# A change to a kernel

A Trainium2 kernel in raw Bass. Each change is traced through the code before it is run; then its result is given, and at the end why.

## The inputs

From the reference program:

~~~python
D_MODEL = 1024
BATCH = 1
SEQ = 512
DEPTH = 2
N_META = 16
N_EVEN = (DEPTH + 1) // 2
N_ODD = DEPTH // 2
S5_WIDTH = D_MODEL // 2
S5_GROUP = 16
S5_GROUPS = S5_WIDTH // S5_GROUP
S5_STATE = 64
S5_DT_MIN = 0.001
S5_DT_MAX = 0.1
SB_HEAD_DIM = 64
SB_WIDTH = D_MODEL // 2
SB_HEADS = SB_WIDTH // SB_HEAD_DIM
SB_BLOCK = 128
HG_WIDTH = D_MODEL
HG_DK = 128
HG_HEADS = HG_WIDTH // HG_DK
HG_DV = HG_WIDTH // HG_HEADS
HG_CHUNK = 64
D_FF = 4 * D_MODEL
IN_AB = S5_WIDTH + 3 * SB_WIDTH
IN_C = 4 * HG_WIDTH
ALPHA = (2.0 * DEPTH) ** 0.25
BETA = (8.0 * DEPTH) ** -0.25
LN_EPS = 1e-5
RMS_EPS = 1e-6
kernel_name = 'hybrid_s5_stickbreak_hgrn2_deepnorm_meta'
~~~

The reference program's inputs, by name, type and shape:

~~~text
x: float32 [1, 512, 1024]
meta: float32 [16, 1024]
w_in_ab: float32 [1, 1024, 2048]
s5_lam_re: float32 [1, 32, 64]
s5_lam_im: float32 [1, 32, 64]
s5_log_dt: float32 [1, 32]
s5_b_re: float32 [1, 32, 64, 16]
s5_b_im: float32 [1, 32, 64, 16]
s5_c_re: float32 [1, 32, 16, 64]
s5_c_im: float32 [1, 32, 16, 64]
s5_d: float32 [1, 32, 16]
s5_w_glu: float32 [1, 512, 512]
s5_b_glu: float32 [1, 512]
w_out_ab: float32 [1, 1024, 1024]
w_in_c: float32 [1, 1024, 4096]
hgrn_gamma: float32 [2, 1024]
hgrn_norm_g: float32 [1, 1024]
w_out_c: float32 [1, 1024, 1024]
ln_mix_g: float32 [2, 1024]
ln_mix_b: float32 [2, 1024]
mlp_w_up: float32 [2, 1024, 4096]
mlp_b_up: float32 [2, 4096]
mlp_w_down: float32 [2, 4096, 1024]
mlp_b_down: float32 [2, 1024]
ln_mlp_g: float32 [2, 1024]
ln_mlp_b: float32 [2, 1024]
~~~

## The kernel

This version passes the check below. Parts that the changes do not touch are left out, as marked.

~~~python
from contextlib import ExitStack
import concourse.bass as bass
from concourse import mybir
ALU = mybir.AluOpType
ACT = mybir.ActivationFunctionType
F32 = mybir.dt.float32
F32R = mybir.dt.float32r
I32 = mybir.dt.int32
P = 128
D = 1024
KC = D // P
SEQ, NMETA = 512, 16
L = SEQ + NMETA
LH = L // 2
LPAD = 640
LEAD = 112
# ... lines 17 to 22 left out
NBLK = 5
NPAIR = 4
# ... lines 25 to 34 left out
    for name, slots, tiles in [
        ("uqk", 6, 12), ("v", 2, 2 * NBLK), ("glu", 1, 4), ("out_ab", 4, 8),
        ("up00", 8, 16), ("down00", 8, 8), ("up01", 8, 16), ("down01", 8, 8),
        *layer1, ("g", 4, 8), ("out_c", 4, 8),
        ("up10", 8, 16), ("down10", 8, 8), ("up11", 8, 16), ("down11", 8, 8),
    ]:
# ... lines 41 to 52 left out
    for name, (_, _, _, tiles) in STAGES.items():
# ... lines 54 to 56 left out
            table.append((by, count[by]))
    return table
# ... lines 59 to 64 stand in the diff
    def step(self, ins):
        ins.then_inc(self.sem, 1)
        self.count += 1
    def settle(self):
        self.eng.wait_ge(self.sem, self.count)
def trunk(nc, x, meta, w_in_ab, s5_lam_re, s5_lam_im, s5_log_dt, s5_b_re, s5_b_im, s5_c_re, s5_c_im,
          s5_d, s5_w_glu, s5_b_glu, w_out_ab, w_in_c, hgrn_gamma, hgrn_norm_g, w_out_c,
          ln_mix_g, ln_mix_b, mlp_w_up, mlp_b_up, mlp_w_down, mlp_b_down, ln_mlp_g, ln_mlp_b, out):
    with ExitStack() as ctx:
        def sb(name, shape, dt=F32, where=ctx):
            return where.enter_context(nc.sbuf_tensor(name, shape, dt))
        def sem(name):
            return ctx.enter_context(nc.semaphore(name))
# ... lines 78 to 86 left out
        hh = sb("hh", [P, KC, LEAD + L], F32R)[:, :, LEAD:]
        hl = sb("hl", [P, KC, LEAD + L], F32R)[:, :, LEAD:]
# ... lines 89 to 96 left out
        ident = sb("ident", [P, P])
# ... lines 98 to 103 left out
        uqk = sb("uqk", [P, 12, L], F32, m0)
        v0 = sb("v0", [P, NBLK, 512], F32, m0)
# ... lines 106 to 120 left out
        meta_tok = sb("meta_tok", [NMETA, D], F32, m0x)
# ... lines 122 to 124 left out
        vq = sb("vq", [P, 4, 4, NCH], F32, m0a)
        m0a.close()
# ... lines 127 to 140 stand in the diff
        def carve(src, at, shape):
            n = 1
# ... lines 143 to 146 left out
        ga, ge = tmq[:, 0, :], tmq[:, 1, :]
# ... lines 148 to 158 left out
        on = kd
# ... lines 160 to 167 left out
        same = sb("same", [P, P], F32, m1)
# ... lines 169 to 176 left out
        m2.close()
        m3 = ExitStack()
# ... lines 179 to 191 stand in the diff
            b = 2 * ((STAGES[name][2] + t) % 2)
            return pb[:, b, :] if name in TOK else pb[:, b:b + 2, 0:LH]
        def halves(ap):
            return ap.rearrange("p (a c) -> p a c", a=2)
        def cols(name, ap):
            return ap[:, NMETA:L] if name in TOK else halves(ap)
# ... lines 198 to 211 left out
        consts = sem("consts")
        att_consts = sem("att_consts")
# ... lines 214 to 220 left out
        mix_ready = sem("mix_ready")
# ... lines 222 to 256 left out
        s5_y = sem("s5_y")
        ge_in = sem("ge_in")
        ge_gate = sem("ge_gate")
        ge_step = sem("ge_step")
# ... lines 261 to 275 stand in the diff
        hmask = sem("hmask")
        f_ln = sem("f_ln")
# ... lines 278 to 392 left out
        def _(pool):
            def low(c):
                if c < NSLOTS:
                    pool.wait_ge(w_hi, c + 1)
                    pool.tensor_tensor(wl[:, c % RING, :], raw[:, c % RING, :],
                                       wh[:, c % RING, :].bitcast(F32), ALU.subtract).then_inc(w_lo, 1)
# ... lines 399 to 402 left out
            def lows_ln(n):
# ... lines 404 to 420 left out
                if n < 3:
                    for m in range(KC):
                        pool.wait_ge(ln_out, 8 * n + m + 1)
                        pool.wait_ge(ln_hi, 8 * n + m + 1)
                        pool.tensor_tensor(flat(name, hl[:, m, :]), flat(name, h[:, m, :]),
                                           flat(name, hh[:, m, :].bitcast(F32)), ALU.subtract).then_inc(ready, 1)
            pool.memset(ident[:, :], 0.0).then_inc(consts, 1)
            pool.wait_ge(consts, 1)
# ... lines 429 to 448 stand in the diff
                pool.wait_ge(bt_turned, q)
# ... lines 450 to 454 left out
                decays(pool, q)
# ... lines 456 to 472 stand in the diff
                pool.wait_ge(ge_step, i * 5 + 1)
                pool.tensor_scalar(ga[:, :], ga[:, :], 0.044715, 1.0, ALU.mult, ALU.add).then_inc(ge_step, 1)
                pool.wait_ge(ge_step, i * 5 + 2)
                pool.tensor_tensor(ga[:, :], ga[:, :], y, ALU.mult).then_inc(ge_step, 1)
                pool.wait_ge(ge_step, i * 5 + 3)
                pool.tensor_scalar(ga[:, :], ga[:, :], -GATE_MAX / 1.5957691216057308, None, ALU.max).then_inc(ge_in, 1)
                pool.wait_ge(ge_gate, i + 1)
                pool.tensor_tensor(y, y, ge[:, :], ALU.mult).then_inc(ge_step, 1)
                pool.wait_ge(ge_step, i * 5 + 4)
                pool.tensor_copy(hh[:, i, :], y).then_inc(ge_step, 1)
                pool.wait_ge(ge_step, i * 5 + 5)
                pool.tensor_tensor(hl[:, i, :], y, hh[:, i, :].bitcast(F32), ALU.subtract).then_inc(y_ready, 1)
# ... lines 485 to 490 left out
            pool.affine_select(out=same[:, :], in_=same[:, :], compare_op=ALU.is_ge, fill=0.0,
                               base=0, pattern=[[1, P]], channel_multiplier=-1).then_inc(consts, 1)
# ... lines 493 to 495 left out
            def out_low(i):
                pool.wait_ge(mix_hi, 4 + i + 1)
                pool.tensor_tensor(ml[:, i, 16:L], (bc, lf)[i % 2][:, 16:L], mh[:, i, 16:L].bitcast(F32),
                                   ALU.subtract).then_inc(mix_ready, 1)
# ... lines 500 to 507 left out
                lows(name)
# ... lines 509 to 515 stand in the diff
                lh, ll = wh[:, c % RING, w0:w0 + P], wl[:, c % RING, w0:w0 + P]
# ... lines 517 to 525 left out
            def run(name, rh, rl, ready_=None, order=None, cols_=256, kcs=KC, first=0, between=None):
                s0, slots, t0, tiles = STAGES[name]
                per = tiles // slots
                for j in range(first, slots):
                    arrived(s0 + j)
                    for k in range(per):
                        t = j * per + k
                        if t0 + t >= 2:
                            pe.wait_ge(*free_bank(name, t))
                        for n, kc in enumerate(order or range(kcs)):
                            if j == 0 and k == 0 and ready_:
                                pe.wait_ge(*ready_(n))
                            mm = products(name, t, s0 + j, kc * cols_ + k * P, rh[:, kc, :], rl[:, kc, :], n == 0, n == kcs - 1)
                            if between and n < kcs - 1:
                                between(t, n)
                        mm.then_inc(tile_done, 1)
                        if between:
                            between(t, kcs - 1)
# ... lines 544 to 561 left out
            def run_tok(name, starts, pieces=None):
                s0, slots, t0, _ = STAGES[name]
                per = len(starts)
                for j in range(slots):
                    c = s0 + j
                    arrived(c)
                    for k, (a, rows) in enumerate(starts):
                        pe.wait_ge(*free_bank(name, j * per + k))
                        o = pb[0:rows, 2 * ((t0 + j * per + k) % 2), 0:256]
                        for kc in range(KC):
                            w = slice(kc * 256, (kc + 1) * 256)
                            pe.matmul(o, hh[:, kc, a:a + rows], wh[:, c % RING, w], start=kc == 0, stop=False)
                            pe.matmul(o, hh[:, kc, a:a + rows], wl[:, c % RING, w], start=False, stop=False)
                            mm = pe.matmul(o, hl[:, kc, a:a + rows], wh[:, c % RING, w], start=False, stop=kc == KC - 1)
                        mm.then_inc(tile_done, 1)
                        if pieces:
                            pieces(k)
# ... lines 579 to 610 left out
            pe.wait_ge(consts, 3)
            pe.wait_ge(x_in, 32)
            for kc in range(KC):
# ... lines 614 to 619 left out
                for t in range(4):
                    o = pb[:, b, NMETA + t * P:NMETA + (t + 1) * P] if t < 3 else pb[:, b + 1, 0:P]
                    mm = pe.transpose(o, x_tok[:, t, kc * P:(kc + 1) * P], ident[:, :])
                mm.then_inc(xt_done, 1)
            pe.wait_ge(rows_in, 16 * NROWS)
            pe.wait_ge(rows_set, 2)
# ... lines 626 to 632 stand in the diff
                for q in range(4):
# ... lines 634 to 640 stand in the diff
                if q:
                    pe.wait_ge(kt_copied, q)
                for ri in range(2):
                    for p in range(4):
                        mm = pe.transpose(pb[:, 4 + ri, p * P:(p + 1) * P],
                                          bt[:, ri, p].rearrange("p a b -> p (a b)"), ident[:, :])
                mm.then_inc(bt_turned, 1)
            def outputs(q):
                pe.wait_ge(ss_ready, q + 1)
                pe.wait_ge(kt_copied, q + 1)
                if 0 < q < 3:
                    pe.wait_ge(s5_y, q + FREE)
                for p in range(4):
                    o = pb[:, y_bank(q) + p // 2, (p % 2) * NCH:(p % 2 + 1) * NCH]
                    pe.matmul(o, kt[:, q % 2, p].rearrange("p a b -> p (a b)"), uj[q % 3][:, p, :],
                              start=p % 2 == 0, stop=False, skip_group_check=True)
                    for ri in range(2):
                        mm = pe.matmul(o, cm[:, q % 2, ri, p, 1:5].rearrange("p a b -> p (a b)"),
                                       ss[:, q % 2, ri, p, 0:NCH],
                                       start=False, stop=(p % 2 == 1 and ri == 1), skip_group_check=True)
                mm.then_inc(y_done, 1)
            turn_b(0)
            for q in range(4):
# ... lines 664 to 673 left out
                for p in range(4):
                    for ri in range(2):
                        mm = pe.matmul(pb[:, 4, p * P:(p + 1) * P], b0r[:, ri, p].rearrange("p a b -> p (a b)"),
                                       cm[:, q % 2, ri, p, 0:CH].rearrange("p a b -> p (a b)"),
                                       start=(p == 0 and ri == 0), stop=(p == 3 and ri == 1), skip_group_check=True)
                mm.then_inc(kern_done, 1)
                if q:
                    outputs(q - 1)
# ... lines 682 to 761 stand in the diff
            layer_norm(1)
# ... lines 763 to 777 left out
            def chunk_sums(i):
                vc = slice(i * P, (i + 1) * P)
                pe.wait_ge(kdt_ready, i * 2 + 2)
                pe.wait_ge(*emptied(f"i{i // 2}", NBLK - 1))
# ... lines 782 to 803 left out
            def pair(p):
                a, b = 2 * p - 2, 2 * p - 1
                def in_f(t, n):
                    if p and n == KC - 1:
                        chunk_sums(a) if t == 0 else head_output(a)
                def in_q(t, n):
                    if p and t == 0 and n == 3:
                        mean_squares(a)
                    if p and n == KC - 1:
                        keys(b) if t == 0 else chunk_sums(b)
                def in_i(k):
                    if p and k == 1:
                        head_output(b)
                    if p and k == 3:
                        mean_squares(b)
                if p == 0:
# ... lines 820 to 826 stand in the diff
                run_tok(f"i{p}", [(0, NMETA)] + [(NMETA + t * P, P) for t in range(4)], in_i)
# ... lines 828 to 845 left out
            for kc in range(KC):
                pe.wait_ge(mix_ready, 4 + kc + 1)
# ... lines 848 to 868 left out
        def _(act):
# ... lines 870 to 872 left out
            def high(c):
                if c < NSLOTS:
                    act.wait_ge(w_in[c % RING], 16 * (c // RING + 1))
                    act.activation(wh[:, c % RING, :], raw[:, c % RING, :], ACT.Copy).then_inc(w_hi, 1)
            def run(name, empty):
                s0, slots, t0, tiles = STAGES[name]
                per = tiles // slots
                for t in range(tiles):
                    act.wait_ge(tile_done, t0 + t + 1)
                    empty(t, dense(name, t), (t0 + t) % 2).then_inc(emptied_by["act"], 1)
                    if (t + 1) % per == 0:
                        high(s0 + t // per + 2)
# ... lines 885 to 895 left out
                (72, 80, hgrn_norm_g.rearrange("l (k c) -> (l k) c", c=P)),
# ... lines 897 to 903 stand in the diff
                if kc == 3:
# ... lines 905 to 907 left out
            act.activation(pt[:, 0, :], cols_b[:, 96:112], ACT.Exp).then_inc(par_act, 1)
            act.wait_ge(par_dve, 2)
            act.activation(pt[:, 3, :], pt[:, 1, :], ACT.Exp).then_inc(par_act, 1)
            act.activation(lbp[:, 3, :], lbp[:, 1, :], ACT.Exp).then_inc(par_act, 1)
            act.activation(lbp[:, 4, :], lbp[:, 2, :], ACT.Exp).then_inc(par_act, 1)
            act.wait_ge(par_dve, 3)
            act.activation(pt[:, 6, :], pt[:, 5, :], ACT.Sin).then_inc(par_act, 1)
            act.activation(pt[:, 7, :], pt[:, 5, :], ACT.Sin, scale=0.5).then_inc(par_act, 1)
# ... lines 916 to 918 left out
            def to_tok(dst, rows=lambda k: P):
                def empty(t, o, par):
                    j, k = divmod(t, NBLK)
                    n = rows(k)
                    return act.activation(dst[0:n, k, j * 256:(j + 1) * 256], pb[0:n, 2 * par, 0:256], ACT.Copy)
                return empty
            run("uqk", to_uqk)
            def u_rows(q):
                for p in range(4):
                    ut = uqk[32 * p:32 * p + 32, q, :].rearrange("p (c j) -> p c j", j=CH)
                    for k in range(CH):
                        ins = act.activation(uj[q % 3][32 * k:32 * k + 32, p, :], ut[:, :, CH - 1 - k], ACT.Copy)
                ins.then_inc(uj_ready, 1)
# ... lines 932 to 939 stand in the diff
                if q:
                    act.wait_ge(added, q)
                for ri in range(2):
                    ins = act.activation(btt[:, ri].rearrange("p a b -> p (a b)"), pb[:, 4 + ri, :], ACT.Copy)
# ... lines 944 to 947 left out
                for k in range(CH):
                    ins = act.activation(
                        kt[32 * k:32 * k + 32, q % 2, :, CH - 1 - k:CH, :],
                        pb[32 * k:32 * k + 32, 4, :].rearrange("p (a t c) -> p a t c", a=4, t=CH)[:, :, 0:k + 1, :],
                        ACT.Copy)
                ins.then_inc(kt_copied, 1)
                if q < 2:
# ... lines 955 to 1001 stand in the diff
                    act.wait_ge(tmp_free, first + t + 1)
                    if bias is None:
                        return act.activation(cols(name, tmp[:, par, :]), o, func)
                    return act.activation(cols(name, tmp[:, par, :]), o, func, bias=bias(t))
                return empty
            s0, _, t0, per = STAGES["glu"]
            for m in range(per):
# ... lines 1009 to 1014 left out
                act.activation(e, e, ACT.Exp, scale=-1.0).then_inc(gate_ready, 1)
            high(s0 + 2)
            for m in range(4):
                act.wait_ge(glu_out, m + 1)
                act.activation(hh[:, m, :], uqk[:, m, :], ACT.Copy).then_inc(mix_hi, 1)
            def guess_inv_sqrt(x_, o, ready_, n):
# ... lines 1021 to 1023 left out
                act.activation(o, o, ACT.Exp, scale=-0.5).then_inc(guessed, 1)
            def run_ln(n, bias=None):
# ... lines 1026 to 1049 left out
                for m in range(KC):
# ... lines 1051 to 1053 left out
                    if n < 3:
                        act.activation(flat(name, hh[:, m, :]), hm, ACT.Identity, bias=b).then_inc(ln_hi, 1)
                    act.activation(hm, hm, ACT.Identity, bias=b).then_inc(ln_out, 1)
            run_ln(0)
            def mlp(layer):
                for half in range(2):
                    c0 = 64 + 32 * layer + 16 * half
# ... lines 1061 to 1065 left out
            def f_gate(n):
# ... lines 1067 to 1074 left out
                act.activation(lf[:, :], e, ACT.Ln, bias=lbp[:, 5, n:n + 1],
                               scale=lbp[:, 6, n:n + 1]).then_inc(f_ln, 1)
            def f_decay(n):
                act.wait_ge(f_b, n + 1)
                act.activation(qd[:, n, :], bc[:, :], ACT.Exp).then_inc(f_exp, 1)
                act.activation(tmq[:, n % 2, :], bc[:, :], ACT.Exp, scale=-1.0).then_inc(f_exp, 1)
            def take_k(i):
                act.wait_ge(k_turned, i + 1)
                act.activation(kdt[0:16, 0, :], pb[0:16, 6, 0:P], ACT.Copy).then_inc(kdt_ready, 1)
# ... lines 1084 to 1162 left out
        def _(dve):
            me = Chain(dve, dve_self)
            TT, TS, STT = dve.tensor_tensor, dve.tensor_scalar, dve.scalar_tensor_tensor
# ... lines 1166 to 1190 left out
            def step(ins):
                me.step(ins)
                me.settle()
# ... lines 1194 to 1267 left out
            def powers_times(o, k1, srcr, srci, neg, done):
# ... lines 1269 to 1276 left out
                if neg:
                    line1 = o[:, 1].rearrange("p a b c -> p (a b c)")
                    STT(line1, line1, -1.0, t.rearrange("p a b c -> p (a b c)"), ALU.mult, ALU.subtract).then_inc(done, 1)
# ... lines 1280 to 1325 left out
            def outputs(q):
                dve.wait_ge(y_done, q + 1)
                for p in range(4):
                    ps = slice(32 * p, 32 * p + 32)
                    ut = uqk[ps, q, :].rearrange("p (c j) -> p c j", j=CH)
                    for t in range(CH):
                        ins = STT(ut[:, :, t], ut[:, :, t], cols_b[ps, 52 + q:53 + q],
                                  pb[32 * t:32 * t + 32, y_bank(q) + p // 2, (p % 2) * NCH:(p % 2 + 1) * NCH],
                                  ALU.mult, ALU.add)
                ins.then_inc(s5_y, 1)
            xr, xi = pb[:, 0:2, 0:LH], pb[:, 2:4, 0:LH]
            va, vb, vc, vd = (vq[:, k] for k in range(4))
            for q in range(4):
# ... lines 1339 to 1355 left out
                step(TT(sr, va, vc, ALU.subtract))
                me.step(TT(va, eq, vd, ALU.mult))
                step(TT(vc, fq, vb, ALU.mult))
                TT(si, va, vc, ALU.add).then_inc(ss_ready, 1)
                dve.wait_ge(ss_ready, q + 1)
# ... lines 1361 to 1414 stand in the diff
                    dve.wait_ge(tile_done, t0 + m + 1)
                    TS(halves(tmp[:, (t0 + m) % 2, :]), dense("glu", m), cols_b[:, 48 + m:49 + m], -GATE_MAX,
                       ALU.add, ALU.max).then_inc(emptied_by["dve"], 1)
                if m >= 1:
                    n = m - 1
                    dve.wait_ge(gate_ready, n + 1)
                    TT(uqk[:, n, :], uqk[:, n, :], tmp[:, (t0 + n) % 2, :], ALU.mult).then_inc(glu_out, 1)
                    dve.wait_ge(glu_out, n + 1)
                    dve.sem_inc(tmp_free, 1)
            for m in range(4):
                dve.wait_ge(mix_hi, m + 1)
                TT(hl[:, m, :], uqk[:, m, :], hh[:, m, :].bitcast(F32), ALU.subtract).then_inc(mix_ready, 1)
            def residual(name):
                _, _, t0, tiles = STAGES[name]
                for t in range(tiles):
                    hm = flat(name, h[:, t, :])
                    wait_tile(name, t)
                    STT(hm, hm, ALPHA, flat(name, tmp[:, (t0 + t) % 2, :]), ALU.mult, ALU.add).then_inc(tmp_free, 1)
# ... lines 1433 to 1437 left out
            def layer_norm(n, scale, bias=None):
# ... lines 1439 to 1444 left out
                for t in range(4):
                    wait_tile(name, t)
                    STT(hm(t), hm(t), scale, flat(name, tmp[:, (t0 + t) % 2, :]), ALU.mult, ALU.add).then_inc(tmp_free, 1)
# ... lines 1448 to 1455 left out
                for m in range(4):
                    TT(cols(name, h[:, m, :]), cols(name, h[:, m, :]), ln_bank(name, 4), ALU.subtract).then_inc(centred, 1)
                for m in range(4, KC):
                    STT(cols(name, h[:, m, :]), cols(name, h[:, m, :]), scale, ln_bank(name, 4), ALU.mult,
                        ALU.subtract).then_inc(centred, 1)
# ... lines 1461 to 1466 left out
                for t in range(4, KC - 1):
# ... lines 1468 to 1470 left out
                    dve.sem_inc(tmp_free, 1)
# ... lines 1472 to 1479 left out
                dve.sem_inc(emptied_by["dve"], 1)
                dve.sem_inc(tmp_free, 1)
# ... lines 1482 to 1485 left out
                STT(cols(name, total[:, :]), ln_bank(name, 4), LN_EPS, cols(name, sqs[:, :]), ALU.add,
                    ALU.subtract).then_inc(var_out, 1)
# ... lines 1488 to 1496 left out
            def hidden(name):
                t0 = STAGES[name][2]
                freed = 2 + tmp_before(name)
                for t in range(16):
# ... lines 1501 to 1507 left out
                    TT(flat(name, hidl[:, t, :]), a, flat(name, hidh[:, t, :].bitcast(F32)), ALU.subtract).then_inc(hid_ready, 1)
# ... lines 1509 to 1543 left out
            mask = same[:, :].bitcast(I32)
            def mask_scores(i):
# ... lines 1546 to 1549 left out
                dve.tensor_copy(d0[:, :, :], elz[:, i:i + 1, :].broadcast_to([P, P, 8])).then_inc(d_ready, 1)
# ... lines 1551 to 1571 left out
            def gate(n):
# ... lines 1573 to 1577 left out
                if n >= 2:
                    dve.wait_ge(mix_ready, 4 + n - 1)
                STT((bc, lf)[n % 2][:, 16:L], on[:, n, 16:L], cols_b[:, 72 + n:73 + n], e, ALU.mult, ALU.mult).then_inc(ho, 1)
# ... lines 1581 to 1587 stand in the diff
                if p:
# ... lines 1589 to 1645 left out
~~~

## The check

Each version is built for the chip and then run in the instruction-level simulator with its race detector on. The run must end, and the outputs must be finite and agree with the reference within bounds. A version can fail by a data race, a semaphore race, a deadlock, NaN or inf, wrong values, a read of memory that it has not written, or a refusal by the build. The simulator fills memory that was never written with NaN and refuses most reads of bytes that still belong to an earlier tile.

## Change 1, to the kernel above

~~~diff
--- before.py
+++ after.py
@@ -59,6 +59,10 @@
 EMPTIED = _emptied()
 FREE = 1
 NROWS = 13
+BIG = 1.0e30
+UNIT_A = 432
+UNIT = (UNIT_A, 400, 512)
+NUNIT = 6 * NPAIR
 class Chain:
     def __init__(self, eng, sem):
         self.eng, self.sem, self.count = eng, sem, 0
@@ -127,14 +131,18 @@
         m0b = ExitStack()
         ntri = sb("ntri", [P, P], F32, m0b)
         nones = sb("nones", [P, P], F32, m0b)
-        vis = sb("vis", [P, P], F32, m0b)
-        qs = sb("qs", [P, L], F32, m0b)
-        ks = sb("ks", [P, LPAD], F32, m0b)
-        vs = sb("vs", [P, NBLK, P], F32, m0b)
+        hide = sb("hide", [P, UNIT_A], F32, m0b)
+        hide0 = sb("hide0", [P, 4 * NMETA], F32, m0b)
+        ident_r = sb("ident_r", [P, P], F32R, m0b)
+        hide_r = sb("hide_r", [P, UNIT_A], F32R, m0b)
+        hide0_r = sb("hide0_r", [P, 4 * NMETA], F32R, m0b)
         al = sb("al", [P, 2, 512], F32, m0b)
-        sp = sb("sp", [P, 2, 512], F32, m0b)
-        later = sb("later", [P, 2, 512], F32, m0b)
-        w_att = sb("w_att", [P, 2, 512], F32, m0b)
+        sp = sb("sp", [P, 6, 512], F32, m0b)
+        sp0 = sb("sp0", [P, 2, 4 * NMETA], F32, m0b)
+        w0 = sb("w0", [P, 2, 4 * NMETA], F32, m0b)
+        lb = sb("lb", [P, 2, 144], F32, m0b)
+        lc = sb("lc", [P, 2, 272], F32, m0b)
+        w_att = sb("w_att", [P, 3, 512], F32, m0b)
         m0b.close()
         m0.close()
         sqs = sb("sqs", [P, L])
@@ -179,13 +187,6 @@
         o_tok = sb("o_tok", [P, 4, D], F32, m3)
         m3.close()
         pb = ctx.enter_context(nc.psum_tensor("pb", [P, 8, 512], F32))
-        UQ = [512] + [max(P * (4 - u), 16) for u in range(1, 5)]
-        UW = [32] + [L - UQ[u] for u in range(1, 5)]
-        def own_block(w, u):
-            if u == 0:
-                return (w[:, 0:32].rearrange("p (a b) -> p a b", a=2),
-                        vis[:, 0:16].unsqueeze(1).broadcast_to([P, 2, 16]))
-            return (w[:, 0:112], vis[:, 16:P]) if u == 4 else (w[:, 0:P], vis[:, :])
         def spans(name):
             return [(0, NMETA, L)] if name in TOK else [(0, 0, LH), (1, LH, L)]
         def dense(name, t):
@@ -261,15 +262,19 @@
         y_ready = sem("y_ready")
         gate_ready = sem("gate_ready")
         glu_out = sem("glu_out")
-        ks_staged = sem("ks_staged")
-        vs_staged = sem("vs_staged")
+        z0_ready = sem("z0_ready")
+        l0_ready = sem("l0_ready")
+        sp0_ready = sem("sp0_ready")
+        acc0_ready = sem("acc0_ready")
+        w0_ready = sem("w0_ready")
+        pv0_done = sem("pv0_done")
+        mask_r = sem("mask_r")
         z_ready = sem("z_ready")
         l_ready = sem("l_ready")
         sp_ready = sem("sp_ready")
         later_ready = sem("later_ready")
         acc_ready = sem("acc_ready")
         w_ready = sem("w_ready")
-        wm_ready = sem("wm_ready")
         pv_done = sem("pv_done")
         o_hi = sem("o_hi")
         o_evac = sem("o_evac")
@@ -429,20 +434,11 @@
             pool.affine_select(out=ident[:, :], in_=ident[:, :], compare_op=ALU.not_equal, fill=1.0,
                                base=0, pattern=[[-1, P]], channel_multiplier=1).then_inc(consts, 1)
             pool.memset(mean_w[:, :], 1.0 / D).then_inc(consts, 1)
-            pool.memset(v0[:, NBLK - 1, :], 0.0).then_inc(consts, 1)
             pool.memset(half_w[:, :], 2.0 / D).then_inc(consts, 1)
             low(0)
             low(1)
             lows("uqk")
             lows("v")
-            def stage_pair(i):
-                if i:
-                    pool.wait_ge(z_ready, i * 10)
-                pool.tensor_copy(qs[:, :], uqk[:, i + 4, :]).then_inc(ks_staged, 1)
-                pool.tensor_copy(ks[:, 0:L], uqk[:, i + 8, :]).then_inc(ks_staged, 1)
-                if i:
-                    pool.wait_ge(pv_done, i * 10 + FREE)
-                pool.tensor_copy(vs[:, :, :], v0[:, :, i * P:(i + 1) * P]).then_inc(vs_staged, 1)
             pool.wait_ge(wb_ready, 1)
             pool.wait_ge(wc_ready, 1)
             for q in range(1, 4):
@@ -456,17 +452,23 @@
                 c_blocks(pool, q).then_inc(cm_ready, 1)
             pool.memset(ntri[:, :], -1.0).then_inc(att_consts, 1)
             pool.memset(nones[:, :], -1.0).then_inc(att_consts, 1)
-            pool.memset(vis[:, :], 1.0).then_inc(att_consts, 1)
-            pool.memset(ks[:, L:LPAD], 0.0).then_inc(att_consts, 1)
+            pool.memset(hide[:, :], 0.0).then_inc(att_consts, 1)
+            pool.memset(hide0[:, :], 0.0).then_inc(att_consts, 1)
             pool.wait_ge(att_consts, 4)
             pool.affine_select(out=ntri[:, :], in_=ntri[:, :], compare_op=ALU.is_ge, fill=0.0,
                                base=0, pattern=[[-1, P]], channel_multiplier=1).then_inc(att_consts, 1)
-            pool.affine_select(out=vis[:, :], in_=vis[:, :], compare_op=ALU.is_gt, fill=0.0,
-                               base=0, pattern=[[1, P]], channel_multiplier=-1).then_inc(att_consts, 1)
-            stage_pair(0)
+            for c0 in (16, 160):
+                pool.affine_select(out=hide[:, c0:c0 + P], in_=hide[:, c0:c0 + P], compare_op=ALU.is_gt, fill=-BIG,
+                                   base=0, pattern=[[1, P]], channel_multiplier=-1).then_inc(att_consts, 1)
+            hide0_v = hide0[:, :].rearrange("p (a b) -> p a b", a=4)
+            pool.affine_select(out=hide0_v, in_=hide0_v, compare_op=ALU.is_gt, fill=-BIG,
+                               base=0, pattern=[[0, 4], [1, NMETA]], channel_multiplier=-1).then_inc(att_consts, 1)
+            pool.affine_select(out=hide[:, 0:16], in_=hide[:, 0:16], compare_op=ALU.is_gt, fill=-BIG,
+                               base=P - NMETA, pattern=[[1, NMETA]], channel_multiplier=-1).then_inc(att_consts, 1)
+            pool.wait_ge(att_consts, 9)
+            pool.affine_select(out=hide[:, 0:16], in_=hide[:, 0:16], compare_op=ALU.is_ge, fill=-BIG,
+                               base=NMETA - P, pattern=[[0, NMETA]], channel_multiplier=1).then_inc(att_consts, 1)
             for i in range(NPAIR):
-                if i:
-                    stage_pair(i)
                 y = uqk[:, i, :]
                 pool.wait_ge(s5_y, 4 + FREE)
                 pool.tensor_tensor(ga[:, :], y, y, ALU.mult).then_inc(ge_step, 1)
@@ -509,7 +511,6 @@
             lows_ln(3)
         @block.tensor
         def _(pe):
-            pe.sem_inc(pv_done, FREE)
             def arrived(c):
                 pe.wait_ge(w_lo, c + 1)
             def products(name, t, c, w0, rh, rl, first, last, hi=True, lo=True):
@@ -626,7 +627,6 @@
             pe.transpose(pb[:, 4, 0:P], lin_a[:, :], ident[:, :])
             pe.transpose(pb[:, 5, 0:112], lin_b[:, :], ident[0:112, 0:112]).then_inc(rows_t, 1)
             pe.wait_ge(xt_res, 16)
-            pe.wait_ge(consts, 4)
             run("uqk", hh, hl, lambda n: (ready, n + 1))
             pe.wait_ge(bc_in, 16 * 6)
             for ri in range(2):
@@ -634,7 +634,7 @@
                     mm = pe.transpose(pb[:, 6 + ri, q * P:(q + 1) * P], cn[:, ri, q].rearrange("p d c -> p (d c)"),
                                       ident[:, :])
             mm.then_inc(c_turned, 1)
-            run_tok("v", [(b * P, min(P, L - b * P)) for b in range(NBLK)])
+            run_tok("v", [(min(b * P, L - P), P) for b in range(NBLK)])
             pe.wait_ge(*emptied("v", 9))
             def turn_b(q):
                 pe.wait_ge(bt_ready, q + 1)
@@ -682,80 +682,119 @@
                 if q < 3:
                     turn_b(q + 1)
             outputs(3)
-            pe.wait_ge(att_consts, 6)
+            pe.wait_ge(att_consts, 10)
+            pe.wait_ge(mask_r, 3)
             pe.wait_ge(rotated, 4)
             pe.wait_ge(kt_copied, 4)
-            def unit(n):
-                return divmod(n, 5)
-            def z(i, n):
-                hd, u = unit(n)
-                ps = slice(64 * hd, 64 * hd + 64)
-                if n == 4:
+            def head(g):
+                i, n = divmod(g, 6)
+                s, hd = divmod(n, 2)
+                return i, n, s, hd, slice(64 * hd, 64 * hd + 64)
+            def z0():
+                pe.wait_ge(s5_y, 3 + FREE)
+                for hd8 in range(8):
+                    i, hd = divmod(hd8, 2)
+                    ps = slice(64 * hd, 64 * hd + 64)
+                    pe.matmul(pb[:, 6 + hd, NMETA * i:NMETA * (i + 1)], uqk[ps, i + 8, 0:P], uqk[ps, i + 4, 0:NMETA],
+                              start=i == 0, stop=False, skip_group_check=True)
+                for hd in range(2):
+                    mm = pe.matmul(pb[:, 6 + hd, 0:4 * NMETA], ident_r[:, :], hide0_r[:, :], start=False, stop=False,
+                                   skip_group_check=True)
+                mm.then_inc(z0_ready, 1)
+            def acc0():
+                pe.wait_ge(sp0_ready, 1)
+                for hd in range(2):
+                    mm = pe.matmul(pb[:, 6 + hd, 0:4 * NMETA], ntri[:, :], sp0[:, hd, :], start=False, stop=True,
+                                   skip_group_check=True)
+                mm.then_inc(acc0_ready, 1)
+            def pv0():
+                pe.wait_ge(w0_ready, 1)
+                for hd8 in range(8):
+                    i, hd = divmod(hd8, 2)
+                    mm = pe.matmul(pb[64 * hd:64 * hd + 64, 7, NMETA * i:NMETA * (i + 1)], v0[:, 0, 64 * hd8:64 * hd8 + 64],
+                                   w0[:, hd, NMETA * i:NMETA * (i + 1)], start=i == 0, stop=i == 3, skip_group_check=True)
+                mm.then_inc(pv0_done, 1)
+            def z(g):
+                i, n, s, hd, ps = head(g)
+                k, q = uqk[ps, i + 8, :], uqk[ps, i + 4, :]
+                if g == 4:
                     pe.wait_ge(s5_y, 4 + FREE)
-                if n >= 5:
-                    pe.wait_ge(w_ready, i * 10 + (n - 4))
-                b = 4 - u
-                if u == 0:
-                    pe.matmul(pb[:, 0, 0:16], ks[ps, 4 * P:5 * P], qs[ps, 512:L], start=True, stop=False,
-                              skip_group_check=True)
-                    mm = pe.matmul(pb[:, 0, 16:32], ks[ps, 0:P], qs[ps, 0:16], start=False, stop=True,
-                                   skip_group_check=True)
+                if g >= 6:
+                    pe.wait_ge(w_ready, g - 5)
+                def part(c0, c1, k0, q0, start=False):
+                    pe.matmul(pb[:, n, c0:c1], k[:, k0:k0 + P], q[:, q0:L], start=start, stop=False, skip_group_check=True)
+                if s == 0:
+                    part(0, 16, L - P, 512, True)
+                    part(16, 160, 384, 384)
+                    part(160, 432, 256, 256)
+                    c, mask = 288, hide_r[:, 0:288]
+                elif s == 1:
+                    part(0, 400, 128, 128, True)
+                    c, mask = P, hide_r[:, 16:144]
                 else:
-                    mm = pe.matmul(pb[:, u, 0:UW[u]], ks[ps, b * P:(b + 1) * P], qs[ps, UQ[u]:L],
-                                   start=True, stop=True)
-                mm.then_inc(z_ready, 1)
-            def acc(i, n):
-                hd, u = unit(n)
-                pe.wait_ge(sp_ready, i * 10 + (n + 1))
-                pe.wait_ge(l_ready, i * 10 + (n + 1))
-                if u:
-                    pe.wait_ge(later_ready, i * 8 + (4 * hd + u))
-                mm = pe.matmul(pb[:, u, 0:UW[u]], ntri[:, :], sp[:, n % 2, 0:UW[u]], start=False, stop=u == 0,
-                               skip_group_check=True)
-                if u:
-                    a = UQ[u - 1] - 16
-                    mm = pe.matmul(pb[:, u, UQ[u - 1] - UQ[u]:UW[u]], nones[:, :], later[:, (n - 1) % 2, a:512],
-                                   start=False, stop=True, skip_group_check=True)
+                    part(0, 512, 0, NMETA, True)
+                    c, mask = P - NMETA, hide_r[:, 32:144]
+                pe.matmul(pb[:, n, 0:c], ident_r[:, :], mask, start=False, stop=False,
+                          skip_group_check=True).then_inc(z_ready, 1)
+            def acc(g):
+                i, n, s, hd, ps = head(g)
+                sa, sb_ = sp[:, hd, :], sp[:, 2 + hd, :]
+                pe.wait_ge(sp_ready, g + 1)
+                def later(c0, c1, x_, stop):
+                    return pe.matmul(pb[:, n, c0:c1], nones[:, :], x_, start=False, stop=stop, skip_group_check=True)
+                pe.matmul(pb[:, n, 0:UNIT[s]], ntri[:, :], sp[:, n, 0:UNIT[s]], start=False, stop=False, skip_group_check=True)
+                if s == 0:
+                    later(144, 160, sa[:, 0:16], False)
+                    later(416, 432, sa[:, 0:16], False)
+                    mm = later(288, 432, sa[:, 16:160], True)
+                elif s == 1:
+                    later(128, 256, sa[:, 160:288], False)
+                    pe.wait_ge(later_ready, 4 * i + hd + 1)
+                    mm = later(256, 400, lb[:, hd, :], True)
+                else:
+                    later(112, 240, sb_[:, 0:P], False)
+                    pe.wait_ge(later_ready, 4 * i + hd + 3)
+                    mm = later(240, 512, lc[:, hd, :], True)
                 mm.then_inc(acc_ready, 1)
-            def pv(i, n):
-                hd, u = unit(n)
-                pe.wait_ge(wm_ready, i * 10 + (n + 1))
-                if n == 0:
-                    pe.wait_ge(vs_staged, i + 1)
-                    pe.wait_ge(s5_y, 4 + FREE)
-                if u == 0:
-                    pe.wait_ge(o_evac, i * 4 + 2 * hd + FREE)
-                    pe.matmul(pb[64 * hd:64 * hd + 64, 7, 0:16], vs[:, 0, 64 * hd:64 * hd + 64],
-                              w_att[:, n % 2, 16:32], start=True, stop=True, skip_group_check=True)
-                b, c = 4 - u, 16 if u == 0 else UW[u]
-                mm = pe.matmul(pb[64 * hd:64 * hd + 64, 5 + hd, UQ[u] - 16:512], vs[:, b, 64 * hd:64 * hd + 64],
-                               w_att[:, n % 2, 0:c], start=u == 0, stop=u == 4, skip_group_check=True)
+            def pv(g):
+                i, n, s, hd, ps = head(g)
+                h8 = 2 * i + hd
+                pe.wait_ge(w_ready, g + 1)
+                if n == 0 and i == 0:
+                    pe.wait_ge(w0_ready, 1)
+                elif n == 0:
+                    pe.wait_ge(o_evac, i)
+                def part(c0, b, x_, start=False, stop=False):
+                    return pe.matmul(pb[ps, 6 + i % 2, c0:512], v0[:, b, 64 * h8:64 * h8 + 64], x_, start=start, stop=stop,
+                                     skip_group_check=True)
+                w = w_att[:, g % 3, :]
+                if s == 0:
+                    part(496, 4, w[:, 0:16], True)
+                    part(368, 3, w[:, 16:160])
+                    mm = part(240, 2, w[:, 160:432])
+                elif s == 1:
+                    mm = part(112, 1, w[:, 0:400])
+                else:
+                    mm = part(0, 0, w[:, 0:512], stop=True)
                 mm.then_inc(pv_done, 1)
-            def pair(i, last):
-                for n in range(10):
-                    acc(i, n)
-                    if n >= 2:
-                        pv(i, n - 2)
-                    if n < 7:
-                        z(i, n + 3)
-                    if n >= 8 and not last:
-                        next_z(i, n - 8)
-                if not last:
-                    next_z(i, 2)
-                pv(i, 8)
-                pv(i, 9)
-            def next_z(i, n):
-                pe.wait_ge(ks_staged, i * 2 + 4)
-                pe.wait_ge(w_ready, i * 10 + (6 + n))
-                z(i + 1, n)
-            pe.wait_ge(ks_staged, 2)
-            z(0, 0)
-            z(0, 1)
-            z(0, 2)
-            for i in range(NPAIR):
-                pair(i, i == NPAIR - 1)
+            z0()
+            z(0)
+            z(1)
+            acc0()
+            for g in range(NUNIT):
+                acc(g)
+                if g == 1:
+                    pv0()
+                if g >= 2:
+                    pv(g - 2)
+                if g % 2 == 0:
+                    for k in (g + 2, g + 3):
+                        if k < NUNIT:
+                            z(k)
+            pv(NUNIT - 2)
+            pv(NUNIT - 1)
             run("glu", hh, hl, lambda n: (y_ready, n + 1), cols_=512, kcs=4)
-            run("out_ab", hh, hl, lambda n: (o_evac, 16 + FREE) if n < 4 else (mix_ready, n - 3),
+            run("out_ab", hh, hl, lambda n: (o_evac, n + 2) if n < 4 else (mix_ready, n - 3),
                 order=[4, 5, 6, 7, 0, 1, 2, 3], between=ln_parts(0, KC))
             layer_norm(0)
             mlp(0, 0)
@@ -820,7 +859,7 @@
                     run_after("f0", 1)
                 else:
                     if p == 1:
-                        pe.wait_ge(consts, 6)
+                        pe.wait_ge(consts, 5)
                     keys(a)
                     run(f"f{p}", hh, hl, between=in_f)
                 run(f"q{p}", hh, hl, between=in_q)
@@ -897,7 +936,6 @@
             ]:
                 act.dma_start(lin_b[r0:r1, :], src).then_inc(rows_in, 16)
             act.dma_start(ldt[96:112, :], s5_log_dt[0].rearrange("(a s) -> a s", s=2)).then_inc(rows_in, 16)
-            act.sem_inc(o_evac, FREE)
             for kc in range(KC):
                 act.wait_ge(xt_res, 2 * (kc + 1))
                 act.activation(hh[:, kc, :], h[:, kc, :], ACT.Copy).then_inc(xt_hi, 1)
@@ -932,8 +970,7 @@
             act.wait_ge(*emptied("uqk", 11))
             u_rows(0)
             u_rows(1)
-            act.wait_ge(consts, 4)
-            run("v", to_tok(v0, lambda k: P if k < NBLK - 1 else NMETA))
+            run("v", to_tok(v0))
             act.wait_ge(zeroed, 1)
             for q in range(4):
                 act.wait_ge(bt_turned, q + 1)
@@ -955,47 +992,61 @@
                     if q == 1:
                         act.wait_ge(y_done, 1)
                     u_rows(q + 2)
-            for i in range(NPAIR):
-                def pre(n):
-                    hd, u = divmod(n, 5)
-                    c = UW[u]
-                    a = al[:, n % 2, 0:c]
-                    act.wait_ge(z_ready, i * 10 + (n + 1))
-                    if n >= 2:
-                        act.wait_ge(sp_ready, i * 10 + (n - 1))
-                    me.step(act.activation(a, pb[:, u, 0:c], ACT.Abs))
-                    me.settle()
-                    me.step(act.activation(a, a, ACT.Exp, scale=-1.0))
-                    me.settle()
-                    act.activation(a, a, ACT.Ln, bias=1.0).then_inc(l_ready, 1)
-                def weigh(n):
-                    hd, u = divmod(n, 5)
-                    c = UW[u]
-                    act.wait_ge(acc_ready, i * 10 + (n + 1))
-                    if n >= 2:
-                        act.wait_ge(pv_done, i * 10 + (n - 1 + FREE))
-                    act.activation(w_att[:, n % 2, 0:c], pb[:, u, 0:c], ACT.Exp).then_inc(w_ready, 1)
-                def outputs(hd):
-                    ps = slice(64 * hd, 64 * hd + 64)
-                    act.wait_ge(pv_done, i * 10 + (5 * hd + 5) + FREE)
-                    act.activation(hh[ps, i + 4, 16:L], pb[ps, 5 + hd, :], ACT.Copy).then_inc(o_hi, 1)
-                    act.activation(hh[ps, i + 4, 0:16], pb[ps, 7, 0:16], ACT.Copy).then_inc(o_hi, 1)
-                for n in range(10):
-                    pre(n)
-                    if n >= 2:
-                        weigh(n - 2)
-                    if n == 7:
-                        outputs(0)
-                    if n == 4:
-                        act.wait_ge(ge_in, i + 1)
-                        me.step(act.activation(ge[:, :], ga[:, :], ACT.Exp, scale=-2.0 * 0.7978845608028654))
-                        me.settle()
-                        me.step(act.activation(ge[:, :], ge[:, :], ACT.Ln, bias=1.0))
-                        me.settle()
-                        act.activation(ge[:, :], ge[:, :], ACT.Exp, scale=-1.0).then_inc(ge_gate, 1)
-                weigh(8)
-                weigh(9)
-                outputs(1)
+            act.wait_ge(att_consts, 10)
+            act.activation(ident_r[:, :], ident[:, :], ACT.Copy).then_inc(mask_r, 1)
+            act.activation(hide_r[:, :], hide[:, :], ACT.Copy).then_inc(mask_r, 1)
+            act.activation(hide0_r[:, :], hide0[:, :], ACT.Copy).then_inc(mask_r, 1)
+            def softplus_part(a, x_):
+                me.step(act.activation(a, x_, ACT.Abs))
+                me.settle()
+                me.step(act.activation(a, a, ACT.Exp, scale=-1.0))
+                me.settle()
+                return act.activation(a, a, ACT.Ln, bias=1.0)
+            def pre(g):
+                n = g % 6
+                c = UNIT[n // 2]
+                act.wait_ge(z_ready, g + 1)
+                if g >= 2:
+                    act.wait_ge(sp_ready, g - 1)
+                softplus_part(al[:, g % 2, 0:c], pb[:, n, 0:c]).then_inc(l_ready, 1)
+            def weigh(g):
+                n = g % 6
+                c = UNIT[n // 2]
+                act.wait_ge(acc_ready, g + 1)
+                if g >= 3:
+                    act.wait_ge(pv_done, g - 2)
+                act.activation(w_att[:, g % 3, 0:c], pb[:, n, 0:c], ACT.Exp).then_inc(w_ready, 1)
+            def outputs(i):
+                act.wait_ge(pv_done, 6 * i + 6)
+                act.activation(hh[:, i + 4, 16:L], pb[:, 6 + i % 2, :], ACT.Copy).then_inc(o_hi, 1)
+            def gelu_gate(i):
+                act.wait_ge(ge_in, i + 1)
+                me.step(act.activation(ge[:, :], ga[:, :], ACT.Exp, scale=-2.0 * 0.7978845608028654))
+                me.settle()
+                me.step(act.activation(ge[:, :], ge[:, :], ACT.Ln, bias=1.0))
+                me.settle()
+                act.activation(ge[:, :], ge[:, :], ACT.Exp, scale=-1.0).then_inc(ge_gate, 1)
+            act.wait_ge(z0_ready, 1)
+            softplus_part(w0[:, :, :], pb[:, 6:8, 0:4 * NMETA]).then_inc(l0_ready, 1)
+            for g in range(NUNIT):
+                i, n = divmod(g, 6)
+                pre(g)
+                if g == 1:
+                    act.wait_ge(acc0_ready, 1)
+                    act.activation(w0[:, :, :], pb[:, 6:8, 0:4 * NMETA], ACT.Exp).then_inc(w0_ready, 1)
+                if g >= 2:
+                    weigh(g - 2)
+                if g == 3:
+                    act.wait_ge(pv0_done, 1)
+                    act.activation(hh[:, 4:8, 0:NMETA], pb[:, 7, 0:4 * NMETA].rearrange("p (a b) -> p a b", a=4),
+                                   ACT.Copy).then_inc(o_hi, 1)
+                if i and n == 2:
+                    outputs(i - 1)
+                if n == 4:
+                    gelu_gate(i)
+            weigh(NUNIT - 2)
+            weigh(NUNIT - 1)
+            outputs(NPAIR - 1)
             def into_tmp(name, func, bias=None):
                 first = tmp_before(name)
                 def empty(t, o, par):
@@ -1361,54 +1412,46 @@
                 if q:
                     outputs(q - 1)
             outputs(3)
-            dve.wait_ge(att_consts, 6)
-            for i in range(NPAIR):
-                def soft(n):
-                    hd, u = divmod(n, 5)
-                    c = UW[u]
-                    o = sp[:, n % 2, 0:c]
-                    dve.wait_ge(l_ready, i * 10 + (n + 1))
-                    if n >= 2:
-                        dve.wait_ge(acc_ready, i * 10 + (n - 1))
-                    me.step(STT(o, pb[:, u, 0:c], 0.0, al[:, n % 2, 0:c], ALU.max, ALU.add))
-                    me.settle()
-                    d, m = own_block(o, u)
-                    TT(d, d, m, ALU.mult).then_inc(sp_ready, 1)
-                def hide(n):
-                    hd, u = divmod(n, 5)
-                    w, m = own_block(w_att[:, n % 2, :], u)
-                    dve.wait_ge(w_ready, i * 10 + (n + 1))
-                    STT(w, w, 1.0, m, ALU.min, ALU.mult).then_inc(wm_ready, 1)
-                def sum_later(n):
-                    hd, u = divmod(n, 5)
-                    if n >= 1:
-                        dve.wait_ge(acc_ready, i * 10 + n)
-                    o, a = later[:, n % 2, :], UQ[u] - 16
-                    dve.wait_ge(sp_ready, i * 10 + (n + 1))
-                    if u == 0:
-                        dve.tensor_copy(o[:, a:512], sp[:, n % 2, 0:16]).then_inc(later_ready, 1)
-                    else:
-                        c = UQ[u - 1] - UQ[u]
-                        me.step(dve.tensor_copy(o[:, a:a + c], sp[:, n % 2, 0:c]))
-                        dve.wait_ge(later_ready, i * 8 + (4 * hd + u))
-                        TT(o[:, a + c:512], sp[:, n % 2, c:UW[u]], later[:, (n - 1) % 2, a + c:512],
-                           ALU.add).then_inc(later_ready, 1)
-                def outputs_low(hd):
-                    ps = slice(64 * hd, 64 * hd + 64)
-                    dve.wait_ge(o_hi, i * 4 + 2 * hd + 2)
-                    for c0, c1, o in [(16, L, pb[ps, 5 + hd, :]), (0, 16, pb[ps, 7, 0:16])]:
-                        TT(hl[ps, i + 4, c0:c1], o, hh[ps, i + 4, c0:c1].bitcast(F32), ALU.subtract).then_inc(o_evac, 1)
-                for n in range(10):
-                    soft(n)
-                    if n % 5 < 4:
-                        sum_later(n)
-                    if n >= 2:
-                        hide(n - 2)
-                    if n == 7:
-                        outputs_low(0)
-                hide(8)
-                hide(9)
-                outputs_low(1)
+            def soft(g):
+                n = g % 6
+                c = UNIT[n // 2]
+                dve.wait_ge(l_ready, g + 1)
+                if g >= 6:
+                    dve.wait_ge(acc_ready, g - 3)
+                STT(sp[:, n, 0:c], pb[:, n, 0:c], 0.0, al[:, g % 2, 0:c], ALU.max, ALU.add).then_inc(sp_ready, 1)
+            def later_a(g, hd):
+                a, o = sp[:, hd, :], lb[:, hd, :]
+                dve.wait_ge(sp_ready, g + 1)
+                me.step(TT(o, a[:, 288:432], a[:, 16:160], ALU.add))
+                me.settle()
+                TT(o[:, P:144], o[:, P:144], a[:, 0:16], ALU.add).then_inc(later_ready, 1)
+            def later_b(g, i, hd):
+                a, b, o = sp[:, hd, :], sp[:, 2 + hd, :], lc[:, hd, :]
+                dve.wait_ge(sp_ready, g + 1)
+                dve.wait_ge(later_ready, 4 * i + hd + 1)
+                me.step(TT(o[:, 0:P], b[:, P:256], a[:, 160:288], ALU.add))
+                TT(o[:, P:272], b[:, 256:400], lb[:, hd, :], ALU.add).then_inc(later_ready, 1)
+            def outputs_low(i):
+                dve.wait_ge(o_hi, i + 2)
+                TT(hl[:, i + 4, 16:L], pb[:, 6 + i % 2, :], hh[:, i + 4, 16:L].bitcast(F32),
+                   ALU.subtract).then_inc(o_evac, 1)
+            dve.wait_ge(l0_ready, 1)
+            STT(sp0[:, :, :], pb[:, 6:8, 0:4 * NMETA], 0.0, w0[:, :, :], ALU.max, ALU.add).then_inc(sp0_ready, 1)
+            for g in range(NUNIT):
+                i, n = divmod(g, 6)
+                s, hd = divmod(n, 2)
+                soft(g)
+                if s == 0:
+                    later_a(g, hd)
+                if s == 1:
+                    later_b(g, i, hd)
+                if g == 4:
+                    dve.wait_ge(o_hi, 1)
+                    TT(hl[:, 4:8, 0:NMETA], pb[:, 7, 0:4 * NMETA].rearrange("p (a b) -> p a b", a=4),
+                       hh[:, 4:8, 0:NMETA].bitcast(F32), ALU.subtract).then_inc(o_evac, 1)
+                if i and n == 3:
+                    outputs_low(i - 1)
+            outputs_low(NPAIR - 1)
             t0 = STAGES["glu"][2]
             for m in range(5):
                 if m < 4:
@@ -1581,7 +1624,7 @@
             for p in range(NPAIR):
                 a, b = 2 * p - 2, 2 * p - 1
                 if p == 1:
-                    dve.wait_ge(consts, 6)
+                    dve.wait_ge(consts, 5)
                 if p:
                     mask_scores(a)
                 clamp(2 * p)
~~~

### Trace

1. The hunks, in the diff's order.
 - Constants: `UNIT = (432, 400, 512)`, `NUNIT = 24`.
 - SBUF `m0b`: `vis`, `qs`, `ks`, `vs`, `later` go. `hide`, `hide0`, their F32R copies, `ident_r`, `sp0`, `w0`, `lb`, `lc` come; `sp` has 6 slots, `w_att` 3.
 - Helpers `UQ`, `UW`, `own_block` go.
 - Semaphores: staging and `wm_ready` go; the `*0_*` set and `mask_r` come.
 - Pool: the `v0` memset and staging go; masks are built on `att_consts`.
 - PE: `v` block 4 starts at row 400; attention is rewritten as `z0/acc0/pv0` and `z/acc/pv`; `consts` 6 becomes 5.
 - ACT: `o_evac` preload goes; `pre`, `weigh`, `outputs` are rewritten.
 - DVE: `soft`, `later_a`, `later_b`, `outputs_low` are rewritten; `consts` becomes 5.

2. Space and aliasing. Old `m0b`: 3*512+2112+2560+2560+4*4096 = 25152 bytes. New: 512+512+1728+256+512+1728+256+4096+12288+512+512+1152+2176+6144 = 32384. Growth is 7232 bytes over the area of the closed `m0a`. Early writers are Pool (bytes 0 to 3008) and ACT's copies (3008 to 5504). The old code's Pool staging already wrote 0 to 8768 at Pool's same place. Do `al`, `w0`, `sp` land on live S5 data? Their writers follow `z0_ready`, which PE raises after `outputs(3)` has read `kt`, `cm`, `ss`. That closes the S5 side. The addresses of `tmq` (`ga`, `ge`) and `same` are left out and stay an unproved risk.

3. Masks. Four memsets give `att_consts` 4, `ntri` 5, two causal blocks 7, `hide0` 8, first `hide[:, 0:16]` 9, wait 9, second 10. Columns 0:16 keep `112+j-p > 0` and `p >= 112`. Keys there are 400+p and queries 512+j, so exactly keys 512 and up that precede the query remain. ACT waits 10 and PE waits 10 and `mask_r` 3, so every mask is written before its read. Each accumulated F32R multiply uses two F32R operands made by ACT.

4. `consts`: ident 1 and 2, `mean_w` 3, `half_w` 4, the `same` select 5. Both printed waits of 6 became 5, matching one removed memset. `v0` block 4 is now 128 real rows, and `to_tok(v0)` evacuates P rows, so nothing of it is unwritten.

5. Score geometry. s=0: 16 columns at keys 400, 144 at 384, 272 at 256, total 432. The mask covers 0:288, with zeros in 144:160. s=1: 400 queries from 128, mask `hide_r[:, 16:144]`. s=2: 512 queries from 16, mask `hide_r[:, 32:144]` over 112 columns, so the query shift is 16. Only the first part starts; the Trainium skill's PSUM page states that this clears the whole bank's bits on the written quadrants, so later parts overwrite and then add.

6. Can -1e30 yield NaN? Abs gives 1e30, Exp of its negative 0, Ln(1) 0, max(-1e30, 0)+0 is 0. After `acc` the value is still about -1e30 and Exp gives 0. Zeros of `ident_r` times 1e30 stay 0. Values stay finite.

7. Suffix sums. `lb` = block 2 (288:432) + block 3 (16:160), plus block 4 on its last 16 columns: queries 384..527. `lc[0:128]` is blocks 1 and 2 for queries 256..383; `lc[128:272]` is block 1's 256:400 plus `lb`. In `acc`, s=1 subtracts `sa[160:288]` at 128:256 and `lb` at 256:400. For s=2, `sb_[0:128]` goes to 112:240 and `lc` to 240:512. For s=0, block 2 takes both `sa[16:160]` and `sa[0:16]`, block 3 takes `sa[0:16]`. All widths agree.

8. Slot reuse. `soft(g)` for g=6 waits `acc_ready` 3, so `acc(2)`, the last PE reader of `sp[:, 0]` and of `lb[:, 0]`, is done. g=8 waits 5, so `acc(4)` has read `lc[:, 0]`. g=23 waits 20, covering `acc(19)`. `al` slot g%2 waits `sp_ready` g-1. `w_att` slot g%3 waits `pv_done` g-2, that is `pv(g-3)`. `later_ready` values are 4i+1..4i+4 and the waits match. `later_b`'s first add increments only the DVE chain, while PE waits for the second add. Is the first one done? The PSUM page calls the VectorE queue strict FIFO, and the two adds write disjoint halves; the vector page gives a DRAIN but warns that it is no visibility fence for a same-engine read. A small doubt remains over completion.

9. Banks. `z(g)` writes bank n after `w_ready` g-5, the Exp of g-6. Banks 0..3 wait `rotated` 4, and bank 4 waits all four S5 outputs. `z0` uses banks 6 and 7 after three outputs. `y_bank` is left out, but PE's waits only for q=1 and 2 fit q=3 lying in bank 4. `pv0` overwrites bank 7 after `w0_ready`, and the two heads start in separate quadrants. `pv(0)` uses bank 6 after the same wait. `pv(6)` needs `o_evac` 1 (the meta read of bank 7), `pv(12)` needs 2 (`outputs_low(0)`), `pv(18)` needs 3. Every reader is covered. The two heads' 64-row tiles never share a score bank.

10. Liveness. PE runs `z0, z(0), z(1), acc0`; ACT answers `z0_ready`, DVE `l0_ready`. PE g=0 needs `sp_ready` 1 and issues z(2), z(3). PE g=1 waits `w0_ready`, which ACT gives after `pre(1)`, needing z(1). ACT g=3 waits `pv0_done`, already due. PE g=4 issues z(7), which needs `w_ready` 2 from ACT g=3. PE g=8 waits `o_evac` 1 from DVE g=4. PE g=14 waits 2, from DVE g=9, needing `o_hi` 2 from ACT g=8 and `pv_done` 6 from PE g=7. The end drains pv(22), pv(23), `outputs(3)`, `outputs_low(3)`. No cycle appears.

11. Exit. `o_evac` reaches 5 = one meta plus four pairs. `out_ab` waits n+2 = 2..5 for chunks 4..7. `glu` may reuse banks 0..3, since `pv(23)` waited for `w_ready` 24. The body of `ln_parts` is left out, so its first bank use cannot be checked against the last read of bank 7.

12. Weighing. The riskiest printed access is the reuse of `sp`, `lb` and `lc` across pairs, closed by `dve.wait_ge(acc_ready, g - 3)`. What remains open is unseen addresses around the larger `m0b`, where a data race would be the likeliest form. No printed line yields a failure, so the forecast is that the version should pass.

Verdict before the run: it passes the check (chance of passing: 77 in 100).

### Result

The version passed the check. It also gave the right result on a Trainium2 chip.

## Why change 1 passed

A near version failed with a data race:

~~~text
PsumBankConflict: PSUM bank conflict (core 0): PE WRITE(pb) and the earlier PE WRITE(pb) both use PSUM bank 6, partitions 0-31, and nothing orders them: the earlier instruction is PE instruction #1011 and engine PE is only synchronized with PE instructions through #998. PSUM collision: two Tensor Engine matmuls from different row tiles (stationary operands at SBUF partitions 0 and 64, tiling mode 64x128) write the same PSUM bank quadrant (partitions 0-127 and 0-127) without ordering. The PE array runs different row tiles of one tiling mode concurrently; on trn2 this is NRT error 1004 (PSUM_COLLISION) at 4 or more fp32 columns per matmul and silently wrong sums at 1-2 columns.
[cut]
~~~

From that version to this one (the hunks that bear on the fault; 6 others are left out):

~~~diff
--- before.py
+++ after.py
@@ -696,12 +696,16 @@
                     i, hd = divmod(hd8, 2)
                     ps = slice(64 * hd, 64 * hd + 64)
-                    pe.matmul(pb[:, 6, NMETA * hd8:NMETA * (hd8 + 1)], uqk[ps, i + 8, 0:P], uqk[ps, i + 4, 0:NMETA],
-                              start=hd8 == 0, stop=False, skip_group_check=True)
-                pe.matmul(pb[:, 6, 0:8 * NMETA], ident_r[:, :], hide0_r[:, :], start=False, stop=False,
-                          skip_group_check=True).then_inc(z0_ready, 1)
+                    pe.matmul(pb[:, 6 + hd, NMETA * i:NMETA * (i + 1)], uqk[ps, i + 8, 0:P], uqk[ps, i + 4, 0:NMETA],
+                              start=i == 0, stop=False, skip_group_check=True)
+                for hd in range(2):
+                    mm = pe.matmul(pb[:, 6 + hd, 0:4 * NMETA], ident_r[:, :], hide0_r[:, :], start=False, stop=False,
+                                   skip_group_check=True)
+                mm.then_inc(z0_ready, 1)
             def acc0():
                 pe.wait_ge(sp0_ready, 1)
-                pe.matmul(pb[:, 6, 0:8 * NMETA], ntri[:, :], sp0[:, :], start=False, stop=True,
-                          skip_group_check=True).then_inc(acc0_ready, 1)
+                for hd in range(2):
+                    mm = pe.matmul(pb[:, 6 + hd, 0:4 * NMETA], ntri[:, :], sp0[:, hd, :], start=False, stop=True,
+                                   skip_group_check=True)
+                mm.then_inc(acc0_ready, 1)
             def pv0():
                 pe.wait_ge(w0_ready, 1)
~~~

The place most easily broken is `z0`. The eight meta scores take operands from `uqk[ps, ...]` with `ps = slice(64 * hd, 64 * hd + 64)`, so the heads alternate between row tiles starting at SBUF partitions 0 and 64. Each writes all 128 PSUM partitions, with no wait between them. What keeps it right is the destination `pb[:, 6 + hd, NMETA * i:NMETA * (i + 1)]`: head 0 stays in bank 6, head 1 in bank 7.

The near version wrote `pb[:, 6, NMETA * hd8:NMETA * (hd8 + 1)]`. Its columns were disjoint, but bank and quadrants were shared. The message names two PE writes to `pb` in bank 6, from stationary operands at partitions 0 and 64, unordered. The rule is in the message and in the Trainium skill's PSUM page: writes from different row tiles of one tiling mode to one bank and quadrant need ordering, and TensorE queue order does not supply it. The mask and `acc0` matmuls follow the same split.

`start=i == 0` now opens each bank once. `z` keeps the heads apart with `pb[:, n, c0:c1]`, since `n` differs by head. `pv0` and `pv` may share a bank: they contract over all 128 partitions, and the heads differ only in output quadrants.

The trace in hindsight. Step 9 decided it: "The two heads' 64-row tiles never share a score bank." It did not work through `z0` or state the row-tile rule, and step 12 ranked the reuse of `sp`, `lb` and `lc` as riskiest instead. The recount agrees: 25152 and 32384 bytes, `att_consts` 10, `consts` 5, `o_evac` 5. Step 2 rested on left-out addresses, step 9 on the left-out `y_bank`, and step 11 on the left-out `ln_parts`. The simulator pass settles those doubts, and the one on the two adds in `later_b`, for the check; the chip run gave the right result.

To carry over. When a change packs small matmuls whose operands start at different SBUF partitions, list each one's row tile, tiling mode, PSUM bank and output quadrants; different row tiles of one tiling mode need different banks or quadrants, or real ordering, even when their columns are disjoint.
